# A change to a kernel

A Trainium2 kernel in raw Bass. Each change is traced through the code before it is run; then its result is given, and at the end why.

## The inputs

From the reference program:

~~~python
D_MODEL = 1024
BATCH = 1
SEQ = 128
DEPTH = 2
DEC_BATCH = 1
DEC_SEQ = 128
PAST_LEN = 128
GRID_W = 64
NA_HEADS = 8
NA_HEAD_DIM = 64
NA_WIDTH = NA_HEADS * NA_HEAD_DIM
NA_WIN_ROWS_MAX = 8
NA_WIN_COLS = 16
NA_QBLOCK_COLS = NA_WIN_COLS
NA_KBAND_COLS = 2 * NA_WIN_COLS
ROPE_BASE = 10000.0
CTX_QBLOCK = 128
SSM_HEADS = 8
SSM_HEAD_DIM = 64
SSM_INNER = SSM_HEADS * SSM_HEAD_DIM
SSM_GROUPS = 2
SSM_STATE = 64
SSM_CONV = 3
SSM_CONV_DIM = SSM_INNER + 2 * SSM_GROUPS * SSM_STATE
SSM_CHUNK = 128
GMLP_GROUPS = 4
GMLP_WIDTH = 512
GMLP_CHUNK = 128
GMLP_GROUP_DIM = GMLP_WIDTH // GMLP_GROUPS
N_BRANCHES = 3
MOE_GROUPS = 4
MOE_EXPERTS_PER_GROUP = 8
MOE_EXPERTS = MOE_GROUPS * MOE_EXPERTS_PER_GROUP
MOE_TOP_K = 2
MOE_D_FF = 256
DEEPNORM_ALPHA = (2 * DEPTH) ** 0.25
DEEPNORM_BETA = (8 * DEPTH) ** -0.25
LN_EPS = 1e-5
RMS_EPS = 1e-5
OFF_Q = 0
OFF_K = OFF_Q + NA_WIDTH
OFF_V = OFF_K + NA_WIDTH
OFF_Z = OFF_V + NA_WIDTH
OFF_XBC = OFF_Z + SSM_INNER
~~~

The reference program's inputs, by name, type and shape:

~~~text
x_prompt: float32 [1, 128, 1024]
x_sample: float32 [1, 128, 1024]
cache_k: float32 [1, 2, 8, 128, 64]
cache_v: float32 [1, 2, 8, 128, 64]
state_ssm: float32 [1, 2, 2, 8, 64, 64]
c: float32 [1, 1024]
c_ctx: float32 [1024]
w_ada: float32 [2, 1024, 6144]
b_ada: float32 [2, 6144]
w_in: float32 [2, 1024, 6928]
na_rpb: float32 [2, 8, 15, 31]
ssm_conv_w: float32 [2, 3, 768]
ssm_conv_b: float32 [2, 768]
ssm_a_log: float32 [2, 2, 8]
ssm_dt_bias: float32 [2, 2, 8]
ssm_d: float32 [2, 8]
ssm_norm_g: float32 [2, 512]
gmlp_ln_g: float32 [2, 512]
gmlp_ln_b: float32 [2, 512]
gmlp_ws: float32 [2, 4, 128, 128]
gmlp_bs: float32 [2, 4, 128]
w_branch: float32 [2, 3, 512, 1024]
w_o: float32 [2, 1024, 1024]
ln_g: float32 [2, 2, 1024]
ln_b: float32 [2, 2, 1024]
moe_w_coarse: float32 [2, 1024, 4]
moe_w_fine: float32 [2, 1024, 32]
moe_w1: float32 [2, 32, 1024, 256]
moe_w3: float32 [2, 32, 1024, 256]
moe_w2: float32 [2, 32, 256, 1024]
~~~

## The kernel

This version passes the check below. Parts that the changes do not touch are left out, as marked.

~~~python
from contextlib import ExitStack
import numpy as np
import concourse.bass as bass
from concourse import mybir
F32 = mybir.dt.float32
F32R = mybir.dt.float32r
BF16 = mybir.dt.bfloat16
I32 = mybir.dt.int32
ALU = mybir.AluOpType
ACT = mybir.ActivationFunctionType
X = mybir.AxisListType.X
P = 128
D = 1024
DC = D // P
L = 2
# ... lines 16 to 28 left out
EG, EPG = 4, 8
# ... lines 30 to 91 left out
N_G = Loop([0] * L, EG)
ADA_BANK = 4
def make_plan(l):
# ... lines 95 to 125 left out
    def gates(b):
# ... lines 127 to 136 left out
    gates(0)
# ... lines 138 to 168 left out
    gates(2)
    gates(1)
# ... lines 171 to 190 left out
    for s in range(2):
        for h in range(2):
            plan.append((f"x2{s}{h}", (6 + h, 2 + h)[s]))
# ... lines 194 to 205 left out
        _use[_name] = (_bank, _n[_bank])
        _n[_bank] += 1
    USE.append(_use)
    assert all(u[0] == USE[0][n][0] for n, u in _use.items() if n in USE[0])
    USES.append(_n)
# ... lines 211 to 217 stand in the diff
    return (g + 1, PREPARED[e]) if g + 1 < EG and e in PREPARED else None
def turn_order():
    order = [("gather", 0, 1)]
    for i in range(NE):
        if prepared_at(i):
# ... lines 223 to 228 left out
LOOP_USES = [0, 0, 0, 0, 1 + EG, EG, 1 + NE, len(TURN_USE)]
N_BANK = [Loop([u[i] for u in USES], LOOP_USES[i]) for i in range(8)]
CONST = dict(ident=128, upto=128, since=128, after=128, before=128, window=128, cos=64, sin=64, rev4=4, rev8=8, iota=128, pick=8)
def const_array():
    r = np.arange(P)
    out = {"ident": np.eye(P)}
# ... lines 235 to 252 left out
    out["iota"] = np.tile(np.arange(128.0), (P, 1))
    out["pick"] = np.zeros((P, 8))
    for j in range(4):
        for which in range(2):
            out["pick"][32 * j + which, 4 * (j % 2) + 2 * (j // 2) + which] = 1.0
    return np.concatenate([np.asarray(out[n], np.float32) for n in CONST], 1)
def bc(ap, axis, n):
    a = ap.unsqueeze(axis)
    shape = list(a.shape)
    shape[axis] = n
    return a.to_broadcast(shape)
def hybrid_backbone(nc, A, O):
    with ExitStack() as ctx:
        def sb(name, shape):
            return ctx.enter_context(nc.sbuf_tensor(name, shape, F32))
        def sem(name):
            return ctx.enter_context(nc.semaphore(name))
        bank = [ctx.enter_context(nc.psum_tensor(f"bank{i}", [P, 512], F32)) for i in range(8)]
        raw = sb("raw", [P, SLOTS, PIECE])
        wh = [ctx.enter_context(nc.sbuf_tensor(f"wh{i}", [P, PIECE], F32R)) for i in range(PARTS)]
        wl = [ctx.enter_context(nc.sbuf_tensor(f"wl{i}", [P, PIECE], F32R)) for i in range(PARTS)]
        cst = sb("cst", [P, sum(CONST.values())])
        x = sb("x", [P, 2, D])
        cT = sb("cT", [P, DC, 32])
        cs = sb("cs", [P, 2, DC])
        mods = [sb(f"mod{l}", [P, N_ADA, 2, DC]) for l in range(L)]
        badas = [sb(f"bada{l}", [P, N_ADA, DC]) for l in range(L)]
        ada_row = sb("ada_row", [P, 512])
        rows_in = sb("rows_in", [28, P])
        cols = sb("cols", [P, 28])
        hrow = sb("hrow", [P, 40])
        rows3 = sb("rows3", [P, 3, NW])
        wsT = sb("wsT", [P, 4, P])
        h0 = sb("h0", [HD, 2, HEADS, HD])
        stout = h0
        h0T = sb("h0T", [P, HEADS, HD])
        xbc = sb("xbc", [P, 6, 2 * P])
        btok = sb("btok", [P, 2 * P])
        tmp = sb("tmp", [P, D])
        ropet = tmp[:, 0:NW]
        small = sb("small", [P, 32])
        stats = sb("stats", [P, 2, 12])
        mean_var = sb("mean_var", [P, 2, 2])
        root = sb("root", [P, 2])
        shift = sb("shift", [P, 1])
        lncol = sb("lncol", [P, L, 2, 2, DC])
        affine = [sb(f"affine{n}", [P, 2, 2, DC]) for n in range(2)]
        dtx = sb("dtx", [P, 10, 2, 16])
        acs = sb("acs", [P, 2, 32])
        dtrow = sb("dtrow", [16, 2 * P])
        sumrow = sb("sumrow", [32, 2 * P])
        wend = sb("wend", [P, 16])
        lg = sb("lg", [P, 2, 36])
        rtr = sb("rtr", [P, 2, 48])
# ... lines 307 to 313 stand in the diff
            start = (nc.sbuf_base + 31) // 32 * 32
            sb(name, [P, kb * 256])
            assert start + kb * 1024 == nc.sbuf_base
            return [nc.alloc_sbuf_tensor_at(n, shape, dt, offset=start + o * 1024) for n, shape, dt, o in tensors]
        hTh, hTl, xgh1, xgl1 = region(
            "tokens", 16,
# ... lines 320 to 326 stand in the diff
            ("v", [P, 2, NW], F32, 8),
            ("uTh", [P, BC, 2 * P], F32R, 0),
            ("uTl", [P, BC, 2 * P], F32R, 20),
            ("gate1", [P, 2, D], F32, 4),
            ("z", [P, 2, NW], F32, 12),
            ("u", [P, 2, NW], F32, 16),
            ("gv", [P, 2, NW], F32, 20),
            ("gate", [P, 2, D], F32, 24),
            ("merged", [P, 2, D], F32, 32),
            ("first0", [P, PIECE], F32, 0),
            ("first1", [P, PIECE], F32, 8),
            ("first2", [P, PIECE], F32, 16),
            ("first3", [P, PIECE], F32, 24),
# ... lines 340 to 345 stand in the diff
            ("ygl", [P, D], F32R, 28),
            ("selg", [P, 2, P], F32R, 32),
            ("selT0", [P, 2, P], F32R, 33),
            ("selT1", [P, 2, P], F32R, 38),
            ("hTTh0", [P, 2, P], F32R, 34),
            ("hTTl0", [P, 2, P], F32R, 35),
            ("sil", [P, FF], F32, 36),
            ("hid", [P, FF], F32, 37))
        qT, kT, cTk, S, pT, yTh, yTl, W, eb, ctS, decay0, cbm, decay1, late3, lnrow, hTTh1, hTTl1 = region(
# ... lines 355 to 365 left out
            ("lnrow", [P, 2, D], F32, 0),
            ("hTTh1", [P, 2, P], F32R, 8), ("hTTl1", [P, 2, P], F32R, 9))
        rows_T = [(yTh, yTl), (yTh, yTl), (uTh, uTl)]
        xgh, xgl, selT = (xgh0, xgh1), (xgl0, xgl1), (selT0, selT1)
        hTTh, hTTl = (hTTh0, hTTh1), (hTTl0, hTTl1)
        bias, kctx, vctx, xs, seg, g2rows = region(
            "context", 8,
            ("bias", [P, HEADS, P], F32, 0),
            ("kctx", [P, HEADS, HD], F32, 4), ("vctx", [P, HEADS, HD], F32, 6),
            ("xs", [P, 2, NW], F32, 0),
            ("seg", [P, 2, 4, P], F32, 4),
            ("g2rows", [P, 2, D], F32, 0))
        decay = (decay0, decay1)
# ... lines 379 to 384 stand in the diff
        for name, n in CONST.items():
            C[name] = cst[:, at:at + n]
            at += n
        slot_full = [sem(f"slot_full{i}") for i in range(SLOTS)]
        slot_free = [sem(f"slot_free{i}") for i in range(SLOTS)]
        first = (first0, first1, first2, first3)
        first_in = [sem(f"first_in{i}") for i in range(DC - SLOTS)]
        late = (first0, first1, first2, late3)
# ... lines 393 to 460 left out
        root_done = sem("root_done")
        s1_act = sem("s1_act")
        s0_act = sem("s0_act")
        gsel_ready = sem("gsel_ready")
        hT_high = sem("hT_high")
# ... lines 466 to 471 stand in the diff
        xg_act = sem("xg_act")
        sil_done = sem("sil_done")
        hidT_high = sem("hidT_high")
        yg_high = sem("yg_high")
        out_stored = sem("out_stored")
        pe_waited = sem("pe_waited")
        pool_waited = sem("pool_waited")
# ... lines 479 to 481 left out
        block = ctx.enter_context(nc.Block())
        def lay(ap, l):
            return ap[l]
        def bank_full(eng, l, name):
            b, n = USE[l][name]
            eng.wait_ge(full[b], N_BANK[b].mixer(l, n + 1))
            return bank[b]
        def bank_free(eng, l, name):
            b, n = USE[l][name]
            eng.wait_ge(free[b], N_BANK[b].mixer(l, n + 1))
            return bank[b]
# ... lines 493 to 503 left out
        LATE = 2 * EPG
        COMMON = EPG + EPG // 2
# ... lines 506 to 523 left out
        PE_COUNTS = [(full[SUM_BANK], 1 + EG, 1 + EG), (full[SUM_BANK + 1], EG, EG), (full[UP_BANK], 1 + NE, 1 + NE),
                     (full[TURN_BANK], TURNS, TURNS)] + [(s, THIRD, THIRD) for s in part_free]
        ACT_COUNTS = [(s, THIRD - (s in part_high[:2]), THIRD) for s in part_high] + [
            (xg_act, 2 * EG, 2 * EG), (sil_done, NE, NE), (hidT_high, NE, NE), (yg_high, 2 * EG, 2 * EG)]
        DVE_COUNTS = [(s, THIRD - (s is part_low[0]), THIRD) for s in part_low] + [
            (free[SUM_BANK], 1 + EG, 1 + EG), (free[SUM_BANK + 1], EG, EG),
            (free[UP_BANK], 1 + NE, 1 + NE), (free[TURN_BANK], TURNS, TURNS),
            (sel_ready, EG - 1, EG), (gsel_ready, EG, EG)]
        def rounds(eng, who, waited, l, begin, stream, counts, straight=True):
# ... lines 533 to 538 left out
            eng.sem_inc(waited, 1)
# ... lines 540 to 567 left out
        def _(sp):
            def source(l, piece):
# ... lines 570 to 580 left out
                if kind == "gate":
                    o = OFF["gate"] + piece[1] * D + piece[2] * 512
# ... lines 583 to 608 left out
            def expert_loads(l, rnd, first, end):
                for i in range(first, end):
# ... lines 611 to 614 left out
                    elif rnd:
# ... lines 616 to 637 left out
            for l in range(L):
# ... lines 639 to 642 left out
                sp.sem_inc(sp_waited, 1)
                more = sp.value_load(need[0:1, 0:1], min_val=0, max_val=1)
                with sp.If(more < 1):
                    expert_loads(l, 0, SLOTS, len(BODY))
                    for i in range(SLOTS):
                        body_emptied(l, 0, len(BODY) - SLOTS + i)
                        sp.sem_inc(slot_full[i], FULL_B[i])
# ... lines 650 to 665 left out
        def _(pool):
            pool.sem_inc(stores_done, 1)
# ... lines 668 to 672 left out
            for n in range(L):
                for qr in range(2):
                    for kr in range(2):
                        src = bass.AP(tensor=A["na_rpb"].tensor,
# ... lines 677 to 681 left out
            for l in range(L):
                pool.wait_ge(ln_used, l + 1)
                pool.sem_inc(pool_waited, 1)
# ... lines 685 to 694 left out
                def load_ada(m):
# ... lines 696 to 699 left out
                    pool.dma_start((adaw0, adaw1)[m % 2][:, :], w[:, c, pair * PIECE:(pair + 1) * PIECE]).then_inc(ada_full[m % 2], 16)
                pool.wait_ge(hT_ready, 5 * l + 5)
                pool.sem_inc(pool_waited, 1)
# ... lines 703 to 705 left out
                pool.sem_inc(pool_waited, 1)
# ... lines 707 to 709 left out
                pool.sem_inc(pool_waited, 1)
# ... lines 711 to 713 left out
                pool.sem_inc(kv_stored, 1)
                for m in range(2, 2 * DC):
                    load_ada(m)
                def lay_gain(k):
                    pool.wait_ge(mod_ready, PAIRS * l + k + 2)
                    pool.sem_inc(pool_waited, 1)
# ... lines 720 to 728 left out
                pool.sem_inc(pool_waited, 1)
# ... lines 730 to 737 left out
                pool.sem_inc(pool_waited, 1)
                pool.dma_start(lay(O["new_state"][0], l).rearrange("r h p n -> p r h n"),
                               stout[:, :, :, :]).then_inc(stored, 16)
                for n in range(2, 8):
# ... lines 742 to 744 left out
                    pool.sem_inc(pool_waited, 1)
                    load_decay(n)
                pool.wait_ge(merge_done, 3 * l + 2)
                pool.sem_inc(pool_waited, 1)
                load_gain(0, gate)
                pool.wait_ge(merge_done, 3 * l + 3)
                pool.sem_inc(pool_waited, 1)
                lay_gain(1)
                load_gain(1, g2rows)
                if l < L - 1:
                    bank_emptied(pool, l, "mT11")
                    pool.sem_inc(pool_waited, 1)
                    w = lay(A["w_ada"], l + 1).rearrange("(p c) n -> p c n", c=DC)
                    for i in range(DC - SLOTS):
                        pool.dma_start(late[i][:, :], w[:, SLOTS + i, 0:PIECE]).then_inc(late_in[i], 16)
# ... lines 760 to 768 stand in the diff
        UNITS = [(s, g) for s in range(2) for g in range(2)]
        @block.tensor
        def _(pe):
            ident = C["ident"]
            owed = []
# ... lines 774 to 778 left out
            def mm(*args, **kw):
                return behind(nc.tensor.matmul(*args, **kw))
            def turn(*args):
                return behind(nc.tensor.transpose(*args))
# ... lines 783 to 788 left out
            def accumulate(l, name, key):
                at, pair, c = key[1:]
                if pair:
                    k = DC * (pair - 1) + c
                    pe.wait_ge(ada_full[k % 2], 16 * (DC * l + k // 2 + 1))
                    w, freed = (adaw0, adaw1)[k % 2], ada_free[k % 2]
                elif at == 0 and c >= SLOTS:
                    pe.wait_ge(first_in[c - SLOTS], 16)
                    w, freed = first[c - SLOTS], None
                elif c >= SLOTS:
# ... lines 799 to 802 left out
                t = bank_free(pe, l, name) if c == 0 else bank[ADA_BANK]
                wv = w[:, :].rearrange("k (v p h c) -> k v h p c", v=2, p=P, h=2)
                for j in range(4):
                    ins = mm(t[32 * j:32 * j + 32, :].rearrange("k (p c) -> k p c", p=P), cT[:, c, :], wv[:, j // 2, j % 2],
# ... lines 807 to 811 left out
                elif freed is not None:
                    ins.then_inc(freed, 1)
            def keep_busy(l, name, n):
                t = bank_free(pe, l, name)
                masks = cst[:, P:3 * P].bitcast(BF16)
                for _ in range(n):
                    ins = mm(t[:, :], masks[:, 0:P], masks[:, 0:512], start=True, stop=True, skip_group_check=True)
                ins.then_inc(full[USE[l][name][0]], 1)
                pe.sem_inc(free[USE[l][name][0]], 1)
            def turn_mod(l, pair, name):
# ... lines 822 to 825 left out
                for c in range(DC // 2):
                    ins = mm(out[:, c], rows[:, c, :], C["pick"].rearrange("k (h a) -> k h a", h=2), start=True, stop=True)
# ... lines 828 to 836 left out
            def mm3(out, a, b, start, stop):
                mm(out, a[0], b[0], start=start, stop=False, skip_group_check=True)
                mm(out, a[0], b[1], start=False, stop=False, skip_group_check=True)
                return mm(out, a[1], b[0], start=False, stop=stop, skip_group_check=True)
            def tokens(c, s):
                return [t[:, c, s * P:(s + 1) * P] for t in (hTh, hTl)]
            def turn4(l, name, chunks, rows=P, width=P):
                b = bank_free(pe, l, name)
                if rows != P or width != P:
                    pe.sem_inc(pe_waited, 1)
                for i, c in enumerate(chunks):
                    ins = turn(b[0:width, i * rows:(i + 1) * rows], c, ident[0:rows, 0:rows])
# ... lines 849 to 855 left out
            def project_half(l, key, h, names, streams=(0, 1)):
                w = parts(l, key, 512)
                for s in streams:
                    if key[0] == "q":
                        pe.wait_ge(hT_ready, 5 * l + (1, 3, 4, 5)[2 * s + h])
                    t = bank_free(pe, l, names[s]) if h == 0 else bank[USE[l][names[s]][0]]
# ... lines 862 to 874 left out
            def channels(l, key, h, name, width, blocks, extra=None):
                w = parts(l, key, width)
                for name, blocks in zip(name, blocks):
                    t = bank_free(pe, l, name) if h == 0 else bank[USE[l][name][0]]
# ... lines 879 to 885 left out
                if extra is not None:
                    t = bank_free(pe, l, extra) if h == 0 else bank[USE[l][extra][0]]
# ... lines 888 to 910 left out
            for s in part_free:
                pe.sem_inc(s, 1)
# ... lines 913 to 919 left out
            for l in range(L):
                def turn_small():
# ... lines 922 to 926 left out
                    pe.sem_inc(pe_waited, 1)
# ... lines 928 to 1004 left out
                for s in range(2):
                    t = bank_free(pe, l, f"sp{s}")
                    for g in range(4):
                        ins = mm(t[:, g * P:(g + 1) * P], wsT[:, g, :], gv[:, s, g * P:(g + 1) * P], start=True, stop=True)
# ... lines 1009 to 1011 left out
                for r, m in enumerate(("upto", "since")):
                    mm(t[:, 16 * r:16 * r + 16].rearrange("p (s h) -> p s h", s=2), C[m], dtx[:, 9, :, 8 * r:8 * r + 8],
                       start=True, stop=True)
                for r, m in enumerate(("after", "before")):
                    ins = mm(t[:, 32 + 8 * r:40 + 8 * r], C[m], dtx[:, 9, 0, 8 * r:8 * r + 8], start=True, stop=True)
                fills(ins, "ac")
                t = bank_free(pe, l, "acT")
                for r, m in enumerate(("upto", "since")):
                    ins = mm(t[0:32, r * P:(r + 1) * P], dtx[:, 9].rearrange("p s h -> p (s h)"), C[m], start=True, stop=True)
                fills(ins, "acT")
                pe.wait_ge(xbc_ready, 3 * l + 3)
                for s in range(2):
                    for g in range(2):
                        t = bank_free(pe, l, f"cb{s}{g}")
                        r = slice(g * HD, (g + 1) * HD)
                        ins = mm(t[:, 0:P], xbc[r, 4, s * P:(s + 1) * P], xbc[r, 5, s * P:(s + 1) * P], start=True, stop=True)
# ... lines 1028 to 1030 left out
                turn(t[:, 0:P], xbc[:, 4, 0:P], ident)
                for g in range(2):
                    ins = mm(t[g * HD:(g + 1) * HD, P:2 * P], ident[:, (1 - g) * HD:(2 - g) * HD], xbc[:, 5, P:2 * P],
# ... lines 1034 to 1037 left out
                for r in range(2):
                    pe.wait_ge(xw_ready, 2 * l + r + 1)
                    t = bank_free(pe, l, f"st{r}")
                    for h in range(HEADS):
                        ins = mm(t[0:HD, h * HD:(h + 1) * HD], xw[:, r, h * HD:(h + 1) * HD],
                                 btok[:, (h // 4) * HD:(h // 4 + 1) * HD], start=True, stop=True)
                    fills(ins, f"st{r}")
                for n in range(9):
                    if 1 <= n < 8:
                        fill(SCAN_FILL[n - 1])
                    if n >= 1:
# ... lines 1049 to 1058 left out
                        for i in range(2):
                            h = 2 * j + i
                            o = yb[:, h * HD:(h + 1) * HD]
                            ins = mm(o, W[:, m % 2, 2 * i, :], xs[:, s, h * HD:(h + 1) * HD], start=True, stop=not s)
                            if s:
                                ins = mm(o, ctS[:, m % 2, i, :], h0T[:, h, :], start=False, stop=True)
# ... lines 1065 to 1081 left out
                def output(pieces, streams):
                    for s in streams:
                        for i in pieces:
                            w = parts(l, ("wo", i), 1024)
                            bank_emptied(pe, l, f"mT{s}{i // 2}")
                            for h in range(2):
                                for c in range(2):
                                    ins = mm3(bank[2 * s + h][:, :], tokens(2 * i + c, s),
# ... lines 1090 to 1101 left out
                rt = bank[USE[l]["rt"][0]]
                def route(s, first, end):
                    for c in range(first, end):
                        ins = mm(rt[:, s * 36:s * 36 + 36], merged[:, s, c * P:(c + 1) * P], rw[:, c, :], start=c == 0, stop=c == DC - 1)
                    return ins
                def turn_back(s):
                    for h in range(2):
                        turn4(l, f"x2{s}{h}", [merged[:, s, (4 * h + i) * P:(4 * h + i + 1) * P] for i in range(4)])
# ... lines 1110 to 1134 left out
                ones = C["rev4"][:, 3:4].to_broadcast([P, P])
                mm(t[:, 0:4], C["before"], one[0], start=True, stop=True)
                mm(t[:, 4:8], ones, one[0], start=True, stop=False)
                mm(t[:, 4:8], C["before"], one[1], start=False, stop=True)
                mm(t[:, 8:12], ones, one[0], start=True, stop=False)
                ins = mm(t[:, 8:12], ones, one[1], start=False, stop=True)
                fills(ins, "rank")
# ... lines 1142 to 1152 stand in the diff
                                a = x2[:, s, (4 * j + i) * P:(4 * j + i + 1) * P]
                                ins = mm(bank[b][:, i * P:(i + 1) * P], a, selg[:, s, :].bitcast(F32), start=s == 0, stop=s == 1)
                    else:
                        pe.wait_ge(gsel_ready, N_G.moe(l, rnd, g + 1))
# ... lines 1157 to 1163 stand in the diff
                        i = BODY.index(key)
                        pe.wait_ge(part_high[i % PARTS], N_PART[i % PARTS].moe(l, rnd, i // PARTS + 1))
                        return wh[i % PARTS]
                    def low_part(key):
                        i = BODY.index(key)
# ... lines 1169 to 1173 left out
                    def up(i):
                        g, e = i // EPG, i % EPG
                        loop_free(rnd, UP_BANK, 1 + i)
                        o = bank[UP_BANK][:, :].rearrange("p (w f) -> p w f", w=2)
                        for h in range(2):
# ... lines 1179 to 1182 left out
                            for c in range(4):
                                for xg in (xgh, xgl):
                                    mm(o, xg[g % 2][:, 4 * h + c, :], w[:, c], start=h == 0 and c == 0 and xg is xgh, stop=False,
                                       skip_group_check=True)
                            w = low_part(("up", i, h))[:, :].rearrange("p (w c f) -> p c w f", w=2, c=4)
                            for c in range(4):
                                ins = mm(o, xgh[g % 2][:, 4 * h + c, :], w[:, c], start=False, stop=h == 1 and c == 3, skip_group_check=True)
# ... lines 1190 to 1195 left out
                    def turn_hidden(i):
                        loop_free(rnd, TURN_BANK, TURN_USE["hidden", i])
                        loop_emptied(pe, l, rnd, UP_BANK, 1 + i)
                        hv = hid[:, :].rearrange("t (p c) -> t c p", c=2)
                        for c in range(2):
                            ins = turn(bank[TURN_BANK][:, c * P:(c + 1) * P], hv[:, c, :], ident)
                        tally(ins, full[TURN_BANK])
                    def down(i, columns=(0, 1)):
                        g, e = i // EPG, i % EPG
# ... lines 1205 to 1207 left out
                        for n in columns:
                            if e == 0:
                                loop_free(rnd, SUM_BANK + n, g + 1 - n)
                            o, ns = bank[SUM_BANK + n][:, :], slice(n * 512, (n + 1) * 512)
                            for c in range(2):
                                for hT in (hTTh, hTTl):
                                    mm(o, hT[last][:, c, :], high[:, c, ns], start=e == 0 and c == 0 and hT is hTTh, stop=False,
                                       skip_group_check=True)
                            low = low_part(("down", i))[:, :].rearrange("p (c n) -> p c n", c=2)
                            for c in range(2):
                                ins = mm(o, hTTh[last][:, c, :], low[:, c, ns], start=False, stop=e == EPG - 1 and c == 1, skip_group_check=True)
                            if e == EPG - 1:
# ... lines 1220 to 1222 left out
                    def scatter(g, last):
                        loop_emptied(pe, l, rnd, *gather_use(g, SELECTED))
                        for n in range(2):
                            loop_emptied(pe, l, rnd, SUM_BANK + n, g + 1 - n)
                            for s in range(2):
# ... lines 1228 to 1230 left out
                                for yg in (ygh, ygl):
                                    ins = mm(bank[2 * s + n][:, :], selT[g % 2][:, s, :], yg[:, n * 512:(n + 1) * 512],
                                             start=opens and yg is ygh,
                                             stop=last and yg is ygl, skip_group_check=True)
# ... lines 1235 to 1238 left out
                    for i in range(NE):
# ... lines 1240 to 1242 left out
                        if i == 0:
                            if rnd == 0 and l < L - 1:
                                turn_mod(l, 0, "adaT_next")
                            gather(tally, rnd, 0, SELECTED)
                        if i:
                            if i % EPG == 1 and i > 1:
                                scatter(i // EPG - 1, False)
# ... lines 1250 to 1253 left out
                    scatter(EG - 1, final)
# ... lines 1255 to 1259 left out
        def _(act):
            A_ = nc.scalar.activation
            act.wait_ge(cond_in, 32)
            A_(tmp[:, 0:16].rearrange("p (s c) -> p s c", s=2), cs[:, :, :], ACT.Silu).then_inc(c_exp, 1)
# ... lines 1264 to 1283 left out
            for l in range(L):
# ... lines 1285 to 1463 left out
                for s in range(2):
                    for h in range(2):
                        t = bank_full(act, l, f"x2{s}{h}")
                        frees(A_(x2[:, s, h * 512:(h + 1) * 512], t[:, :], ACT.Copy), f"x2{s}{h}")
                        act.drain().then_inc(x2_rows, 1)
# ... lines 1469 to 1477 left out
                def stream(tally, rnd, final):
# ... lines 1479 to 1481 left out
                    def summed(g):
                        for n in range(2):
                            b = SUM_BANK + n
                            act.wait_ge(full[b], loop_uses(b, l, rnd, g + 1 - n))
                            tally(A_(ygh[:, n * 512:(n + 1) * 512], bank[b][:, :], ACT.Copy), yg_high)
                    def gathered(g, j):
                        b, n = gather_use(g, j)
                        act.wait_ge(full[b], loop_uses(b, l, rnd, n))
                        tally(A_(xgh[g % 2][:, 4 * j:4 * j + 4, :], bank[b][:, :].rearrange("p (c t) -> p c t", c=4), ACT.Copy), xg_act)
# ... lines 1491 to 1497 left out
                    for i in range(NE):
                        g, e = i // EPG, i % EPG
# ... lines 1500 to 1503 left out
                        tally(A_(sil[:, :], bank[UP_BANK][:, 0:FF], ACT.Silu), sil_done)
# ... lines 1505 to 1509 left out
                        tally(A_(hTTh[i == NE - 1][:, :, :], bank[TURN_BANK][:, 0:FF].rearrange("p (c t) -> p c t", c=2), ACT.Copy), hidT_high)
# ... lines 1511 to 1514 left out
                        if i + 1 < NE and prepared_at(i + 1):
                            to, j = prepared_at(i + 1)
                            if j < SELECTED:
                                gathered(to, j)
                    summed(EG - 1)
# ... lines 1520 to 1526 left out
                else:
# ... lines 1528 to 1531 left out
                    A_(small[:, 1:2], small[:, 0:1], ACT.Copy, scale=-1.0 / D)
# ... lines 1533 to 1539 left out
        def _(dve):
            V = nc.vector
            drain = dve.drain
            def tt(o, a, b, op):
                return V.tensor_tensor(o, a, b, op)
            for s in free:
                dve.sem_inc(s, 1)
            dve.sem_inc(ln_used, 1)
            V.memset(cT[:, :, :], 0.0)
            drain()
            dve.wait_ge(c_exp, 1)
            V.tensor_copy(cT[:, :, 0:2].rearrange("p c s -> p s c"), tmp[:, 0:16].rearrange("p (s c) -> p s c", s=2)).then_inc(c_ready, 1)
# ... lines 1552 to 1557 stand in the diff
                V.reciprocal(root[:, :], root[:, :])
                drain()
            def row_stats(t, s, width):
                for i in range(width // 512):
                    V.bn_stats(stats[:, s, 6 * i:6 * i + 6], t[:, s, i * 512:(i + 1) * 512])
            def layer_norm(l, n, t, width, g, b):
# ... lines 1564 to 1568 left out
                for s in range(2):
# ... lines 1570 to 1573 left out
                    tt(t[:, s, :], t[:, s, :], b, ALU.add)
                    drain()
            def modulation(l, pair, name):
# ... lines 1577 to 1580 left out
                frees(tt(mods[to][:, 2 * pair:2 * pair + 2].rearrange("p a s c -> p c a s"),
                         t[:, 0:4 * DC].rearrange("p (c a s) -> p c a s", a=2, s=2),
                         bc(badas[to][:, 2 * pair:2 * pair + 2].rearrange("p a c -> p c a"), 3, 2), ALU.add), name)
                if pair != 1:
                    sec = 1 if pair == 0 else 4
                    drain()
                    V.tensor_scalar(mods[to][:, sec], mods[to][:, sec], 1.0, None, ALU.add)
                    if to or pair:
# ... lines 1589 to 1594 left out
                        tt(affine[n][:, 1], affine[n][:, 1], mods[to][:, sec - 1], ALU.add)
# ... lines 1596 to 1605 left out
            for l in range(L):
# ... lines 1607 to 1609 left out
                def rows(which, n):
                    gain, shift_ = (mod[:, 1], mod[:, 0]) if l == 0 and n == 0 else (affine[n][:, 0], affine[n][:, 1])
                    t = bank_full(dve, l, f"{which}10")
                    for c in range(4):
                        ins = V.tensor_scalar(merged[:, 1, c * P:(c + 1) * P], t[:, c * P:(c + 1) * P],
                                              gain[:, 1, c:c + 1], shift_[:, 1, c:c + 1], ALU.mult, ALU.add)
# ... lines 1616 to 1622 left out
                def turned(b, name, high, low):
                    t = bank[USE[l][name][0]]
# ... lines 1625 to 1630 left out
                def residual(out, n):
# ... lines 1632 to 1634 left out
                    def product(s):
                        for h in range(2):
                            t = bank_full(dve, l, f"{out}{s}{h}")
                            frees(tt(tmp[:, h * 512:(h + 1) * 512], t[:, :], gains[:, s, h * 512:(h + 1) * 512], ALU.mult), f"{out}{s}{h}")
                        drain()
                    def added(s):
                        V.scalar_tensor_tensor(out=x[:, s, :], in0=x[:, s, :], scalar=ALPHA, in1=tmp[:, :], op0=ALU.mult, op1=ALU.add)
# ... lines 1642 to 1644 left out
                    def spread(s):
# ... lines 1646 to 1648 left out
                        V.tensor_scalar(root[:, s:s + 1], mean_var[:, s, 1:2], EPS, None, ALU.add).then_inc(var_ready, 1)
# ... lines 1650 to 1655 left out
                    def finished(s, mean, shifted):
# ... lines 1657 to 1661 left out
                        for h in range(2):
                            hs = slice(h * 512, (h + 1) * 512)
                            V.scalar_tensor_tensor(out=x[:, s, hs], in0=x[:, s, hs], scalar=root[:, s:s + 1], in1=lnrow[:, 1, hs],
                                                   op0=ALU.mult, op1=ALU.add).then_inc(out_ready, 1)
                    product(0)
                    if last:
# ... lines 1668 to 1675 left out
                        V.tensor_scalar(root[:, 0:1], small[:, 2:3], 1.0 / D, EPS, ALU.mult, ALU.add)
                        drain().then_inc(var_ready, 1)
                        finished(0, small[:, 1:2], ALU.add)
# ... lines 1679 to 1689 left out
                    if n:
                        dve.sem_inc(ln_used, 1)
# ... lines 1692 to 1724 left out
                def rope(name, dst):
# ... lines 1726 to 1737 left out
                    tt(dst, dst, ropet[:, :], ALU.add).then_inc(qk_dve, 1)
# ... lines 1739 to 1811 left out
                def merge(b):
# ... lines 1813 to 1816 left out
                    for h in range(2):
                        hs = slice(h * 512, (h + 1) * 512)
                        if b == 1 and h:
                            for s in range(2):
# ... lines 1821 to 1823 left out
                                tt(merged[:, s, hs], merged[:, s, hs], tmp[:, s * 512:(s + 1) * 512], ALU.add).then_inc(row_merged, 1)
# ... lines 1825 to 1936 left out
                for n in range(9):
# ... lines 1938 to 1956 left out
                    if n >= 1:
                        m = n - 1
                        s, j = m // 4, m % 4
                        if m % 4 == 0:
                            for r, mask in enumerate(("upto", "since")):
                                tt(cbm[:, r], cbraw[:, s], bc(C[mask], 1, 2), ALU.mult)
# ... lines 1963 to 1972 left out
                        tt(W[:, m % 2, 0:4:2, :], W[:, m % 2, 0:4:2, :], W[:, m % 2, 1:4:2, :], ALU.add).then_inc(W_ready, 1)
# ... lines 1974 to 2007 left out
                V.tensor_reduce(r_(4, 5), lg[:, :, 0:4], X, ALU.max)
# ... lines 2009 to 2012 left out
                def first(a, n, rev, m):
                    tt(r_(a, a + n), r_(a, a + n), bc(C[rev], 1, 2), ALU.mult)
                    drain()
                    V.tensor_reduce(r_(m, m + 1), r_(a, a + n), X, ALU.max)
# ... lines 2017 to 2019 left out
                def choose(rnd, g):
                    for s in range(2):
                        ins = V.tensor_scalar(selg[:, s, :], C["iota"], place[:, s, rnd:rnd + 1], rtr[:, s, g + 8:g + 9],
# ... lines 2023 to 2025 left out
                dve.sem_inc(onehot_ready, 1)
                for s in range(2):
                    tt(tmp[:, 512 + 32 * s:544 + 32 * s].rearrange("p (e g) -> p e g", g=4),
                       lg[:, s, 4:36].rearrange("p (g e) -> p e g", g=4), bc(rtr[:, s, 8:12], 1, 8), ALU.mult)
                drain()
                V.tensor_reduce(r_(16, 24), tmp[:, 512:576].rearrange("p (s e g) -> p s e g", s=2, g=4), X, ALU.add)
                drain()
                V.tensor_reduce(r_(6, 7), r_(16, 24), X, ALU.max)
# ... lines 2034 to 2038 left out
                V.tensor_reduce(rank[:, 12:13], rank[:, 8:12], X, ALU.max)
                tt(rank[:, 0:8].rearrange("p (s g) -> p s g", s=2), rank[:, 0:8].rearrange("p (s g) -> p s g", s=2), r_(8, 12), ALU.mult)
                drain()
                V.tensor_scalar(need[0:1, 0:1], rank[0:1, 12:13], float(P), None, ALU.is_gt)
                drain().then_inc(need_ready, 1)
                V.tensor_reduce(place[:, :, 0:1], rank[:, 0:8].rearrange("p (s g) -> p s g", s=2), X, ALU.add)
                drain()
                V.tensor_scalar(place[:, :, 1:2], place[:, :, 0:1], -float(P), None, ALU.add)
# ... lines 2047 to 2049 left out
                def second_choice():
                    first(24, 8, "rev8", 5)
                    V.scalar_tensor_tensor(out=r_(16, 24), in0=r_(24, 32), scalar=-BIG, in1=r_(16, 24), op0=ALU.mult, op1=ALU.add)
                    drain()
                    V.tensor_reduce(r_(7, 8), r_(16, 24), X, ALU.max)
# ... lines 2055 to 2059 left out
                def finish_routing():
                    first(32, 8, "rev8", 5)
                    dve.wait_ge(rt_exp, 2 * l + 2)
                    V.tensor_reduce(r_(41, 42), r_(0, 4), X, ALU.add)
                    V.tensor_scalar(r_(42, 43), r_(40, 41), 1.0, None, ALU.add)
# ... lines 2065 to 2074 left out
                    tt(r_(24, 32), r_(24, 32), r_(32, 40), ALU.add)
                    drain()
                    for s in range(2):
                        tt(gates[:, s, :].rearrange("p (g e) -> p g e", g=4), bc(rtr[:, s, 24:32], 1, 4), bc(rtr[:, s, 8:12], 2, 8), ALU.mult)
                    drain()
                def begin(tally, rnd):
                    if rnd:
                        tally(choose(rnd, 0), sel_ready)
# ... lines 2083 to 2089 stand in the diff
                def stream(tally, rnd, final, begins=0, ends=NE):
                    def piece(j):
                        if j < len(BODY):
                            lower(tally, rnd, j)
                    def gathered(g, j):
                        b, n = gather_use(g, j)
                        if j < SELECTED:
                            dve.wait_ge(xg_act, N_G.moe(l, rnd, g) * 2 + j + 1)
                            part = (slice(None), slice(4 * j, 4 * j + 4))
                            tally(tt(xgl[g % 2][part], bank[b][:, :].rearrange("p (c t) -> p c t", c=4), xgh[g % 2][part].bitcast(F32),
                                     ALU.subtract), free[b])
# ... lines 2101 to 2106 stand in the diff
                        for n in range(2):
                            b = SUM_BANK + n
                            dve.wait_ge(yg_high, N_G.moe(l, rnd, g) * 2 + (n + 1))
                            tally(tt(ygl[:, n * 512:(n + 1) * 512], bank[b][:, :],
                                     ygh[:, n * 512:(n + 1) * 512].bitcast(F32), ALU.subtract), free[b])
                    if begins == 0:
# ... lines 2113 to 2118 left out
                        gathered(0, SELECTED)
                    for i in range(begins, ends):
                        g, e = i // EPG, i % EPG
                        dve.wait_ge(sil_done, N_E.moe(l, rnd, i + 1))
                        tally(V.scalar_tensor_tensor(out=hid[:, :], in0=bank[UP_BANK][:, FF:2 * FF], scalar=gg[:, g % 2, e:e + 1],
                                                     in1=sil[:, :], op0=ALU.mult, op1=ALU.mult), free[UP_BANK])
# ... lines 2125 to 2128 left out
                        tally(tt(hTTl[i == NE - 1][:, :, :], bank[TURN_BANK][:, 0:FF].rearrange("p (c t) -> p c t", c=2),
# ... lines 2130 to 2140 left out
                        if e == max(PREPARED) + 1 and g + 2 < EG:
# ... lines 2142 to 2150 left out
                    if ends == NE:
                        summed(EG - 1)
# ... lines 2153 to 2156 left out
_SHAPES = dict(y_prompt=(1, P, D), y_sample=(1, P, D), new_k=(1, L, HEADS, P, HD), new_v=(1, L, HEADS, P, HD),
               new_state=(1, L, 2, HEADS, HD, HD))
def kernel(**inputs):
# ... lines 2160 to 2171 left out
    arrays, ins, outs = {}, {}, {}
    for name, w in a.items():
        arrays[f"in_{name}"] = w
        ins[name] = nc.dram_tensor(f"in_{name}", w.shape, _mybir.dt.from_np(w.dtype), kind="ExternalInput").ap()
    for name, shape in _SHAPES.items():
        outs[name] = nc.dram_tensor(f"out_{name}", shape, F32, kind="ExternalOutput").ap()
# ... lines 2178 to 2180 left out
~~~

## The check

Each version is built for the chip and then run in the instruction-level simulator with its race detector on. The run must end, and the outputs must be finite and agree with the reference within bounds. A version can fail by a data race, a semaphore race, a deadlock, NaN or inf, wrong values, a read of memory that it has not written, or a refusal by the build. The simulator fills memory that was never written with NaN and refuses most reads of bytes that still belong to an earlier tile.

## Change 1, to the kernel above

~~~diff
--- before.py
+++ after.py
@@ -211,7 +211,7 @@
 SUM_BANK, UP_BANK, TURN_BANK = 4, 6, 7
 PREP = 3
 SELECTED = PREP - 1
-PREPARED = {1: 0, 3: 1, 5: SELECTED}
+PREPARED = {1: SELECTED, 3: 0, 5: 1}
 FIRST_GATHER = {0: (UP_BANK, 0), 1: (TURN_BANK, 0), SELECTED: (SUM_BANK, 0)}
 def prepared_at(i):
     g, e = i // EPG, i % EPG
@@ -307,7 +307,8 @@
         gates = sb("gates", [P, 2, E])
         rank = sb("rank", [P, 16])
         place = sb("place", [P, 2, 2])
-        gsel = sb("gsel", [P, 2, EPG])
+        gsel = sb("gsel", [P, 2, EPG + 1])
+        slot_row = ctx.enter_context(nc.sbuf_tensor("slot_row", [P, 2], I32))
         gg = sb("gg", [P, 2, EPG])
         need = ctx.enter_context(nc.sbuf_tensor("need", [1, 1], I32))
         def region(name, kb, *tensors):
@@ -320,7 +321,7 @@
             ("hTh", [P, DC, 2 * P], F32R, 0), ("hTl", [P, DC, 2 * P], F32R, 8),
             ("xgh1", [P, DC, P], F32R, 0), ("xgl1", [P, DC, P], F32R, 8))
         (q, k, v, uTh, uTl, gate1, z, u, gv, gate, merged,
-         first0, first1, first2, first3, adaw0, adaw1, x2, xgh0, xgl0, ygh, ygl, selg, selT0, selT1, hTTh0, hTTl0, sil, hid) = region(
+         first0, first1, first2, first3, adaw0, adaw1, x2, grow, xgh0, xgl0, ygh, ygl, selg, selT0, selT1, hTTh0, hTTl0, sil, hid) = region(
             "mixer_rows", 40,
             ("q", [P, 2, NW], F32, 0),
             ("k", [P, 2, NW], F32, 4),
@@ -340,6 +341,7 @@
             ("adaw0", [P, PIECE], F32, 24),
             ("adaw1", [P, PIECE], F32, 32),
             ("x2", [P, 2, D], F32, 0),
+            ("grow", [P, D], F32, 8),
             ("xgh0", [P, DC, P], F32R, 16),
             ("xgl0", [P, DC, P], F32R, 20),
             ("ygh", [P, D], F32R, 24),
@@ -379,6 +381,7 @@
         xw = seg[:, :, :, :].rearrange("p a b c -> p a (b c)")
         bias_rows = nc.dram_tensor("bias_rows", (L, P, HEADS, P), F32).ap()
         decay_rows = nc.dram_tensor("decay_rows", (L, 16, 2, P), F32).ap()
+        token_rows = [nc.dram_tensor(f"token_rows{l}", (2 * P, D), F32).ap() for l in range(L)]
         gain_rows = nc.dram_tensor("gain_rows", (L, 2, 2, D), F32).ap()
         h0_in = h0[:, :, :, :].rearrange("p r h n -> p (r h n)").rearrange("p (h r n) -> p h r n", h=HEADS, r=2)
         C, at = {}, 0
@@ -466,6 +469,9 @@
         rt_in = sem("rt_in")
         rt_exp = sem("rt_exp")
         x2_rows = sem("x2_rows")
+        tokens_laid = sem("tokens_laid")
+        slots_known = sem("slots_known")
+        grow_in = sem("grow_in")
         onehot_ready = sem("onehot_ready")
         need_ready = sem("need_ready")
         sel_ready = sem("sel_ready")
@@ -760,9 +766,21 @@
                     pool.wait_ge(ada_rows, PAIRS * (l + 1) + 1)
                     pool.sem_inc(pool_waited, 1)
                 pool.dma_start(lnrow[:, :, :], lay(A["ln_rows"], l)[0].partition_broadcast(P)).then_inc(lnload, 16)
+                pool.wait_ge(x2_rows, 4 * (l + 1))
+                pool.sem_inc(pool_waited, 1)
+                pool.dma_start(token_rows[l].rearrange("(s t) n -> t s n", s=2), x2[:, :, :]).then_inc(tokens_laid, 16)
+                pool.wait_ge(tokens_laid, 16 * (l + 1))
+                def gather_rows(g):
+                    pool.wait_ge(slots_known, (EG - 1) * l + g)
+                    pool.sem_inc(pool_waited, 1)
+                    pool.indirect_dma_start(grow[:, :], None, token_rows[l],
+                                            bass.IndirectOffsetOnAxis(ap=slot_row[:, g % 2:g % 2 + 1], axis=0)).then_inc(grow_in, 16)
+                gather_rows(1)
                 pool.wait_ge(x_full, l + 1)
                 pool.sem_inc(pool_waited, 1)
                 pool.dma_start(lnrow[:, :, :], lay(A["ln_rows"], l)[1].partition_broadcast(P)).then_inc(lnload, 16)
+                for g in range(2, EG):
+                    gather_rows(g)
                 pool.wait_ge(stored, l * 48 + 48)
                 pool.sem_inc(stores_done, 1)
             pool.wait_ge(stored, 16 * 3 * L)
@@ -1142,11 +1160,15 @@
                 def loop_free(rnd, b, n):
                     pe.wait_ge(free[b], loop_uses(b, l, rnd, n))
                 def gather(tally, rnd, g, j):
-                    if j == 0:
+                    if j == (0 if g == 0 else SELECTED):
                         pe.wait_ge(sel_ready, N_G.moe(l, rnd, g + 1))
                     b, n = gather_use(g, j)
                     loop_free(rnd, b, n)
-                    if j < SELECTED:
+                    if j < SELECTED and g and rnd == 0:
+                        pe.wait_ge(grow_in, 16 * ((EG - 1) * l + g))
+                        for i in range(4):
+                            ins = turn(bank[b][:, i * P:(i + 1) * P], grow[:, (4 * j + i) * P:(4 * j + i + 1) * P], ident)
+                    elif j < SELECTED:
                         pe.wait_ge(x2_rows, 4 * l + 3 + j)
                         for i in range(4):
                             for s in range(2):
@@ -1157,7 +1179,7 @@
                         for s in range(2):
                             turn(bank[b][:, s * P:(s + 1) * P], selg[:, s, :].bitcast(F32), ident)
                         for s in range(2):
-                            ins = mm(bank[b][:, 256:256 + EPG], selg[:, s, :].bitcast(F32), gsel[:, s, :], start=s == 0, stop=s == 1)
+                            ins = mm(bank[b][:, 256:256 + EPG + 1], selg[:, s, :].bitcast(F32), gsel[:, s, :], start=s == 0, stop=s == 1)
                     tally(ins, full[b])
                 def stream(tally, rnd, final):
                     def high_part(key):
@@ -1552,6 +1574,12 @@
             dve.wait_ge(once, 48)
             for s in x_norm:
                 dve.sem_inc(s, 1)
+            tt(tmp[:, 128:256], C["ident"], C["iota"], ALU.mult)
+            drain()
+            V.tensor_reduce(gsel[:, 0, EPG:EPG + 1], tmp[:, 128:256], X, ALU.add)
+            drain()
+            V.tensor_scalar(gsel[:, 1, EPG:EPG + 1], gsel[:, 0, EPG:EPG + 1], float(P), None, ALU.add)
+            drain()
             def inverse_root(l, n, var):
                 V.tensor_scalar(root[:, :], var, EPS, None, ALU.add).then_inc(var_ready, 1)
                 dve.wait_ge(root_done, 6 * l + n + 1)
@@ -2083,7 +2111,7 @@
                         weigh(tally, 0)
                         lower(tally, rnd, 0)
                 def weigh(tally, g):
-                    tally(V.tensor_copy(gsel[:, :, :], gates[:, :, g * EPG:(g + 1) * EPG]), gsel_ready)
+                    tally(V.tensor_copy(gsel[:, :, 0:EPG], gates[:, :, g * EPG:(g + 1) * EPG]), gsel_ready)
                 def select(tally, rnd, g):
                     tally(choose(rnd, g), sel_ready)
                     weigh(tally, g)
@@ -2101,6 +2129,8 @@
                         else:
                             dve.wait_ge(full[b], loop_uses(b, l, rnd, n))
                             V.tensor_copy(gg[:, g % 2, :], bank[b][:, 256:256 + EPG])
+                            if g and rnd == 0:
+                                V.tensor_copy(slot_row[:, g % 2:g % 2 + 1], bank[b][:, 256 + EPG:257 + EPG]).then_inc(slots_known, 1)
                             tally(V.tensor_copy(selT[g % 2][:, :, :], bank[b][:, 0:256].rearrange("p (s t) -> p s t", s=2)), free[b])
                             drain()
                     def summed(g):
~~~

### Trace

1. Hunks in order.
- `PREPARED` becomes `{1: SELECTED, 3: 0, 5: 1}` with `SELECTED` = 2. This reorders the three gathers of the next group and the `TURN_BANK` uses.
- `gsel` widens to [P,2,9]; `slot_row` [P,2] I32 is new.
- `grow` [P,D] is added to "mixer_rows" at 8 KiB.
- DRAM `token_rows0/1` [256,1024] are new.
- Semaphores `tokens_laid`, `slots_known`, `grow_in` are new.
- Pool stores `x2`, then runs three indirect DMAs per layer.
- PE `gather`: the `sel_ready` wait moves, transposes of `grow` replace matmuls for g>0 in round 0, and the gate matmul has 9 columns.
- DVE fills `gsel[:, :, 8]` once through `tmp[:, 128:256]`.
- `weigh` writes columns 0:8.
- DVE copies `slot_row` in `gathered` and increments `slots_known`.

2. Index column. `ident * iota`, summed along the row, gives p; the second stream gets p+128. A drain separates each dependent pair. `weigh` writes only columns 0:8, so column 8 survives. `tmp[:, 128:256]` lies clear of `tmp[:, 0:16]`, which ACT writes before `c_exp`. Whether `once` at 48 covers the load of `cst` is decided in left-out lines.

3. Index product. `mm(bank[b][:, 256:256 + EPG + 1], ...)` fills columns 256..264, within the 512-column bank. An occupied slot gets its token number 0..255, exact in fp32. An empty slot has a zero column in `selg`, so its index is 0: a legal row, finite data. Its gate is also 0 and its `selT` entries are 0, so the row contributes nothing. The I32 destination is in SBUF, so the 4-byte write rule for PSUM does not apply.

4. Orientation. The old matmul gave [feature, slot] from `x2` and `selg`. The new one transposes `grow` [slot, feature] chunk 4j+i into the same 128 columns. The values agree. `token_rows` row s*128+t comes from `x2[t, s]`, matching p and p+128.

5. Pool store and gather. ACT increments `x2_rows` four times per layer; Pool waits 4 then 8. Pool then waits `tokens_laid` at 16 and 32 before the indirect read. The Trainium skill's DMA page says two DMAs on one engine are not ordered and that the completion semaphore is what orders them. `pool.wait_ge(tokens_laid, 16 * (l + 1))` supplies it.

6. Counts. `slots_known`: g = 1,2,3 gives 1,2,3 in layer 0 and 4,5,6 in layer 1. `grow_in`: 16,32,48, then 64,80,96. Only round 0 increments, and only round 0 reads `grow`, so later rounds leave both counts alone.

7. Is `grow` overwritten while read? PE transposes group 1 at i=3 and i=5. Pool's load for group 2 waits `slots_known`=2, set by DVE after the full count of gather (2, SELECTED), issued at i=9. TensorE matmuls complete in program order, so the transposes are done. `slot_row` column 1 is rewritten for g=3 only after gathers that follow the `grow_in` wait for g=1. Both close.

8. `grow` against its neighbours, 8..12 KiB. `first1` covers 8..16 KiB and is reloaded through `late` for layer 1. Pool waits `ada_rows` at `PAIRS * (l + 1) + 1` before the new code, by name after those pieces were consumed; the increment is left out. `x2` ends at 8 KiB and `xgh0` begins at 16 KiB. No overlap with a live tensor is visible.

9. Could Pool's earlier wait block? The second `lnrow` load now follows `gather_rows(1)`. That gather needs `slots_known`, produced from routing and group 1's selection. The printed lines show no dependence of that chain on the second `lnrow` load.

10. Is `selg` protected? `choose` for g+2 runs at `e == max(PREPARED) + 1`, which is 6. In later rounds gather (g+1, 1) at e=5 still reads `selg`. DVE's `gathered` for it waits `xg_act`, which ACT raises after the full bank. That runs before e=6, so the order holds. The `sel_ready` wait at `SELECTED` for g>0 is the first read in the new order.

11. Is `selT[g % 2]` protected at its new, earlier write? Take g=2, slot 0. Previously `SELECTED` was prepared at e=5, so at i=13. Now `prepared_at(9)` yields (2, SELECTED). The last reader of slot 0 is `scatter(0)`, which reads `selT[g % 2][:, s, :]`. PE runs it under `if i % EPG == 1 and i > 1`, at `i // EPG - 1` = 0: i=9. Reader and overwrite now fall in the same iteration.

12. Which comes first on PE at i=9? DVE's only printed guard in `gathered(2, SELECTED)` is `dve.wait_ge(full[b], loop_uses(b, l, rnd, n))`. It protects `scatter(0)` only if PE issues the gather after that scatter. The gather call is in left-out lines, either before the scatter or after it. Printed evidence points to the former: `turn_order` tests `prepared_at(i)` first in its iteration, and ACT handles `prepared_at(i + 1)` at the end of iteration i, before the Silu of i+1. The three lines above `if i == 0:` have to hold `up(i)` and define no printed g or e.

13. Follow that order. At i=9 PE transposes `selg` for group 2 into `TURN_BANK`, runs the 9-column matmul and raises the full count. PE goes on to `up(9)` and then `scatter(0)`. DVE, at the end of its iteration 8, sees the count and executes `selT[0] <- ...` for group 2. Nothing printed makes it wait for `scatter(0)`. The scatter's own waits, `gather_use(0, SELECTED)` and the `SUM_BANK` counts, concern earlier events and do not hold DVE back.

14. Repeat for the next group: i=17 prepares (3, SELECTED) into `selT[1]` while `scatter(1)`, also at i=17, reads `selT[1]`. With the old e=5, the DVE copy came after hidden-turn counts that PE issues later than the scatter. The two slots sufficed then; at e=1 three groups' selections would be live. `gg[g % 2]` is different: DVE last used that parity at i=7, and its `sil_done` wait of i=8 comes behind `up(8)`, which PE starts only after that use's `free[UP_BANK]` count, so it closes.

15. Remaining operands. The indirect call follows the order out, no out offset, in, in offset, on the Pool queue, as the skill's DMA page requires for indirect DMAs. `gsel` and `slot_row` add a few bytes; a space total cannot be formed from the printed lines.

16. Weighing. The index path, `grow` and the new semaphore counts hold together. The weak place is the unaltered copy into `selT[g % 2]`, moved from e=5 to e=1 where `scatter(g - 2)` still reads the same slot. If the gather comes before the scatter in the PE iteration, as the evidence suggests, a write and a read of `selT` are unordered; wrong values would be its consequence, and the race detector should report first. Only a gather issued after the scatter, in unseen lines, would save it. The forecast is a data race on `selT`, with some doubt for that placement.

Verdict before the run: it fails with a data race (chance of passing: 36 in 100).

### Result

The version failed with a data race.

~~~text
RaceCondition: Single-core race (core 0)
WRITE(selT0_77) without proper synchronization with prior op READ(selT0_77) which is PE instruction #1835, but this WRITE is only synchronized with PE instructions through #1817.
Prior Instruction I-4411 :  PE Matmult out=[dt.float32@bank1_set:[[512, 128], [1, 512]]] in=[dt.float32r@ygl_75_set+512:[[1024, 128], [1, 512]], dt.float32r@selT0_77_set:[[256, 128], [1, 128]]] start_tensor_calc=False stop_tensor_calc=False tile_size=(128, 128) tile_position=(0, 0) 
Current Instruction I-20502 : DVE TensorCopy out=[dt.float32r@selT0_77_set:[[256, 128], [1, 256]]] in=[dt.float32@bank7_set:[[512, 128], [1, 256]]]  update:S[free7]++1
~~~

## Trying a fix

Steps 11 to 13 found this: PE #1835 is `scatter(0)` reading `selT0` with `ygl` into bank 1, and DVE I-20502 is the group 2 copy from bank 7, ordered only through #1817. A third slot keeps the early gather; slot `g % 3` also cures step 14's repeat.

~~~diff
--- before.py
+++ after.py
@@ -322,5 +322,5 @@
             ("xgh1", [P, DC, P], F32R, 0), ("xgl1", [P, DC, P], F32R, 8))
         (q, k, v, uTh, uTl, gate1, z, u, gv, gate, merged,
-         first0, first1, first2, first3, adaw0, adaw1, x2, grow, xgh0, xgl0, ygh, ygl, selg, selT0, selT1, hTTh0, hTTl0, sil, hid) = region(
+         first0, first1, first2, first3, adaw0, adaw1, x2, grow, xgh0, xgl0, ygh, ygl, selg, selT0, selT1, selT2, hTTh0, hTTl0, sil, hid) = region(
             "mixer_rows", 40,
             ("q", [P, 2, NW], F32, 0),
@@ -350,4 +350,5 @@
             ("selT0", [P, 2, P], F32R, 33),
             ("selT1", [P, 2, P], F32R, 38),
+            ("selT2", [P, 2, P], F32R, 39),
             ("hTTh0", [P, 2, P], F32R, 34),
             ("hTTl0", [P, 2, P], F32R, 35),
@@ -369,5 +370,5 @@
             ("hTTh1", [P, 2, P], F32R, 8), ("hTTl1", [P, 2, P], F32R, 9))
         rows_T = [(yTh, yTl), (yTh, yTl), (uTh, uTl)]
-        xgh, xgl, selT = (xgh0, xgh1), (xgl0, xgl1), (selT0, selT1)
+        xgh, xgl, selT = (xgh0, xgh1), (xgl0, xgl1), (selT0, selT1, selT2)
         hTTh, hTTl = (hTTh0, hTTh1), (hTTl0, hTTl1)
         bias, kctx, vctx, xs, seg, g2rows = region(
@@ -1252,5 +1253,5 @@
                                     bank_free(pe, l, f"moe{s}{n}")
                                 for yg in (ygh, ygl):
-                                    ins = mm(bank[2 * s + n][:, :], selT[g % 2][:, s, :], yg[:, n * 512:(n + 1) * 512],
+                                    ins = mm(bank[2 * s + n][:, :], selT[g % 3][:, s, :], yg[:, n * 512:(n + 1) * 512],
                                              start=opens and yg is ygh,
                                              stop=last and yg is ygl, skip_group_check=True)
@@ -2132,5 +2133,5 @@
                             if g and rnd == 0:
                                 V.tensor_copy(slot_row[:, g % 2:g % 2 + 1], bank[b][:, 256 + EPG:257 + EPG]).then_inc(slots_known, 1)
-                            tally(V.tensor_copy(selT[g % 2][:, :, :], bank[b][:, 0:256].rearrange("p (s t) -> p s t", s=2)), free[b])
+                            tally(V.tensor_copy(selT[g % 3][:, :, :], bank[b][:, 0:256].rearrange("p (s t) -> p s t", s=2)), free[b])
                             drain()
                     def summed(g):
~~~

Group 2 now writes `selT2`; group 3 reuses `selT0` at i=17, behind the full count of a gather that PE issues long after `scatter(0)`. A new round's group 0 copy likewise follows `scatter(3)`. The slot takes 39 to 40 KiB of the 40 KiB region, free beside `selT1`, with the tail of `merged` already dead. No count changes. The doubt is a later fault around `grow`, `slot_row` or layer 1, which the race may have hidden. Chance of passing: 77 in 100.

The patched version failed with a data race.

~~~text
RaceCondition: Single-core race (core 0)
WRITE(merged_63) without proper synchronization with prior op READ(selT0_77) which is PE instruction #5431, but this WRITE is only synchronized with PE instructions through #5429.
Prior Instruction I-12489 :  PE Matmult out=[dt.float32@bank3_set:[[512, 128], [1, 512]]] in=[dt.float32r@ygl_75_set+512:[[1024, 128], [1, 512]], dt.float32r@selT0_77_set+128:[[256, 128], [1, 128]]] start_tensor_calc=False stop_tensor_calc=True tile_size=(128, 128) tile_position=(0, 0)  update:S[full3]++1
Current Instruction I-19649 : ACT Activation wait:S[x_last]>=1 out=[dt.float32@merged_63_set:[[2048, 128], [1, 1024]], dt.float32@small_set:[[32, 128], [1, 1]]] in=[dt.float32@x_set:[[2048, 128], [1, 1024]], 0, 1, 0] func=ActivationFunctionType.Identity 
~~~

### A second try, on top of the first

The first race is gone; the first patch fell short and made this one. With `g % 3`, group 3 uses `selT0` at 33 KiB instead of `selT1` at 38 KiB. PE #5431 is the last `scatter(3)` matmul, for `s` = 1 into bank 3. ACT I-19649 waits only for `x_last` >= 1 and, through #5429, PE is likely known finished just with stream 0's bank 1. Its output starts at `merged` element 0 and is 1024 floats wide, so it covers 32 to 36 KiB, `selT0` included. Formerly 38 KiB lay outside that half. A repair can keep the final scatter's selection out of 32 to 36 KiB. Swapping the offsets of `selT0` and `selT1` does so and keeps ACT's overlap with stream 1, which a longer wait would lose.

~~~diff
--- before.py
+++ after.py
@@ -348,6 +348,6 @@
             ("ygl", [P, D], F32R, 28),
             ("selg", [P, 2, P], F32R, 32),
-            ("selT0", [P, 2, P], F32R, 33),
-            ("selT1", [P, 2, P], F32R, 38),
+            ("selT0", [P, 2, P], F32R, 38),
+            ("selT1", [P, 2, P], F32R, 33),
             ("selT2", [P, 2, P], F32R, 39),
             ("hTTh0", [P, 2, P], F32R, 34),
~~~

The final scatter again reads 38 KiB, the place it read before the change, so ACT's write of 32 to 36 KiB meets only `selT1`, whose reader `scatter(1)` ended many matmuls earlier. Group 0's first write at 38 KiB follows a gather issued after the turns of `merged`, as at 33 KiB. Counts and space totals stay the same. What remains is some other end-of-layer writer or the values, which no run has reached. Chance of passing: 86 in 100.

The patched version passed the check.

The passing run confirms the two mends together: a third selection slot, and the last group's slot outside the half of `merged` that ACT overwrites. It was not run on a chip. The patch cures the fault, keeps gather `SELECTED` at e=1, adds no wait, and costs 1 KiB of the region. `selT[g % 3]` also covers step 14's pair, which no run reported. Which ACT line writes `merged` is left out. The second try says that ACT's write of 32 to 36 KiB meets only `selT1`; of the three selection slots that is so, but by the printed offsets the write also covers `selg`, `hTTh0` and `hTTl0`, which neither patch moves.

## Why change 1 failed

A buffer of two slots is safe only while the overwrite for group g+2 is ordered after the last read for group g. In the kernel before the change `SELECTED` stood at e=5, so group 2's gather came at i=13, after the scatter at i=9, and the wait on `full[b]` protected the copy. At e=1 that wait ends before the scatter, so three selections are live and need three slots.

The second fault came with the first patch. The offsets in a region are part of the synchronisation: a tile may lie under another only if the other's write is ordered after the tile's last read, by a wait or by an order that already holds. The kernel's final scatter read `selT1`, outside the half of `merged` that ACT fills while stream 1 is still being summed. That placement, and no wait, kept the two apart.

A chip would be exposed as well: the Trainium skill's architecture page says that engines run in parallel and calls unsynchronised concurrent access to the same memory a real hazard.

The trace in hindsight. Steps 11 to 13 decided it: reader and overwrite share i=9, and the `full[b]` wait does not cover the scatter. Step 12 rested on left-out lines for the gather's place; the first message settles that DVE's synchronisation ends before the scatter's read. Step 13's "PE goes on to `up(9)` and then `scatter(0)`" remains a guess: `up` issues 2 x 12 = 24 matmuls, which do not fit in the 18 instructions of the message if its lower number ends the gather, but the message does not say what that number is. Step 14 was right that three selections would be live, and the patched version gives them three slots. Step 8 compared `grow` with its neighbours; the offsets of the `selT` tiles under `merged` led to a fault only with the first patch. The doubts on `once`, `ada_rows` and space met no complaint in the patched version.

To carry over. When a schedule table moves a prefetch earlier, recompute for each double-buffered tile the iteration of the overwrite and of the last read two groups back. Check that the overwrite is ordered after that read, for instance by a count that is raised after it; if both fall in one iteration, the order of the calls inside it decides. If a slot is added instead, check which slot the last group now uses and who else writes those bytes.
